# A change to a kernel

A Trainium2 kernel in raw Bass. Each change is traced through the code before it is run; then its result is given, and at the end why.

## The inputs

From the reference program:

~~~python
D_MODEL = 1024
BATCH = 1
SEQ = 256
DEPTH = 2
GRID_W = 64
CTX_LEN = 256
N_EVEN = (DEPTH + 1) // 2
N_ODD = DEPTH // 2
EPS = 1e-6
ROPE_BASE = 10000.0
BLOCK = 128
F_GROUPS = 4
F_GROUP_DIM = 128
F_WIDTH = F_GROUPS * F_GROUP_DIM
MLA_HEADS = 8
MLA_NOPE = 64
MLA_ROPE = 32
MLA_V = 64
MLA_Q_RANK = 384
MLA_KV_RANK = 256
MLA_WIDTH = MLA_HEADS * MLA_V
MLA_SCALE = 1.0 / math.sqrt(MLA_NOPE + MLA_ROPE)
EVEN_SPLITS = (F_WIDTH, F_WIDTH, MLA_Q_RANK, MLA_KV_RANK, MLA_ROPE, MLA_WIDTH)
EVEN_IN = sum(EVEN_SPLITS)
KV_COL0 = 2 * F_WIDTH + MLA_Q_RANK
KV_COL1 = KV_COL0 + MLA_KV_RANK + MLA_ROPE
EVEN_OUT = F_WIDTH + MLA_WIDTH
GQA_HEADS = 16
GQA_KV_HEADS = 4
GQA_GROUP = GQA_HEADS // GQA_KV_HEADS
GQA_HEAD_DIM = 64
WINDOW = 128
GQA_Q = GQA_HEADS * GQA_HEAD_DIM
GQA_KV = GQA_KV_HEADS * GQA_HEAD_DIM
GQA_WIDTH = GQA_Q
GQA_SCALE = 1.0 / math.sqrt(GQA_HEAD_DIM)
ODD_SPLITS = (GQA_Q, GQA_KV, GQA_KV, GQA_WIDTH)
ODD_IN = sum(ODD_SPLITS)
HEAD_DIM = 64
N_BRANCH = 4
def setup_inputs(seed=0):
    out = dict(first_inputs(seed))
    for name, value in second_inputs(seed + 1).items():
        if name != "x":
            out[name + "_2"] = value
    return out
def setup_inputs(seed=0):
    import zlib
    import numpy as np
    out = dict(_drawn_inputs(seed))
    spreads = {}
    factors = {'ctx': 3.235,
     'b_mod': 4.642,
     'norm_g': 8.0,
     'e_q_norm': 8.0,
     'e_w_qb': 4.067,
     'e_kv_norm': 8.0,
     'o_sink': 8.0,
     'b_ada_2': 3.238,
     'pool_scale_2': 24.47,
     'b_up_2': 8.0}
    for name, (base, spread) in spreads.items():
        noise = np.random.default_rng([zlib.crc32(name.encode()), seed]).standard_normal(out[name].shape)
        drawn = base * np.exp(spread * noise) if base else spread * noise
        out[name] = __import__('jax').numpy.asarray(drawn.astype(out[name].dtype))
    for name, factor in factors.items():
        out[name] = (out[name] * factor).astype(out[name].dtype)
    return out
~~~

## The kernel

This version passes the check below. Parts that the changes do not touch are left out, as marked.

~~~python
from contextlib import ExitStack
# ... lines 2 to 7 stand in the diff
AX_X = mybir.AxisListType.X
P = 128
D = 1024
KD = D // P
N = 256
TC = N // P
TALL = 2 * TC
COLS = 512
FW, QR, KVR, ROPE = 512, 384, 256, 32
# ... lines 17 to 19 left out
BW = 256
FH = 4
# ... lines 22 to 38 left out
K_ID, K_ONE, K_CAUSAL, K_WIN, K_ROPE = 0, 128, 256, 384, 512
K_INV = K_ROPE + TC * 96
K_N = K_INV + 8
KE_CH, KE_SEQ = 0, 2 * P
# ... lines 43 to 57 stand in the diff
LAYER_MODS = [("g1", 1, True), ("sh2", 1, False), ("sc2", 1, False), ("g2", 1, True),
              ("next shift", 1, False), ("next scale", 1, False)]
def mod_jobs(mods, c, group):
    _, streams, rows = mods[c]
# ... lines 62 to 64 left out
def first_jobs():
    lo, hi, last = (0, 1, 2, 3), (4, 5, 6, 7), (7,)
    jobs = [(("vec",), last)] + mod_jobs(FIRST_MODS, 0, last) + mod_jobs(FIRST_MODS, 1, last)
# ... lines 68 to 108 left out
    lo, hi = (0, 1, 2, 3), (4, 5, 6, 7)
    jobs = [(("xT", i), lo) for i in range(4)] + [(("cols",), (7,))]
# ... lines 111 to 136 left out
GATES_BESIDE = (0, 1, 2, 3, 7, 8)
# ... lines 138 to 146 left out
        assert name not in place, name
# ... lines 148 to 152 left out
COUNTS = {
    "dve_order": (0, 0), "act_order": (0, 0), "pool_order": (0, 0),
    "xn_ready": (2 * TALL, 2 * TC), "acc_used": (len(FIRST_MODS), len(LAYER_MODS)),
    "tanh_done": (12, 0), "q_lat": (4 + 4, 0), "kpe_ready": (1 + 2, 0), "okv_act": (2, 0),
# ... lines 157 to 162 stand in the diff
    def __init__(self, layer=None):
        self.layer = layer
        self.place = FIRST_PLACE if layer is None else LAYER_PLACE
        self.mods = FIRST_MODS if layer is None else LAYER_MODS
        self.slabs = FIRST_SLABS if layer is None else LAYER_SLABS
    def of(self, before, per, n):
        return n if self.layer is None else self.layer * per + (before + n)
    def at(self, name, n):
        return self.of(*COUNTS[name], n)
# ... lines 172 to 174 left out
    def slab(self, name):
        n = self.slabs.index(name)
        if self.layer is None:
            return n % WSLOTS, n // WSLOTS
        s = (len(FIRST_SLABS) + n) % WSLOTS
# ... lines 180 to 187 stand in the diff
    def section(self, sec, per=0):
        self.sec, self.per = sec, per
        self.start, self.n = self.start + self.n, 0
    def link(self, ins):
        self.n += 1
        ins.then_inc(self.sem, 1)
# ... lines 194 to 200 stand in the diff
        def sb(name, shape, dt=F32, where=ctx):
            return where.enter_context(nc.sbuf_tensor(name, shape, dt))
        def sem(name):
            return ctx.enter_context(nc.semaphore(name))
        bank = [ctx.enter_context(nc.psum_tensor(f"bank{b}", [P, COLS], F32)) for b in range(8)]
# ... lines 206 to 212 stand in the diff
        ctanh = sb("silu_c_tanh", [P, 24])
# ... lines 214 to 229 left out
        ones = kst[:, K_ONE:K_ONE + P]
# ... lines 231 to 233 left out
        even = ExitStack()
# ... lines 235 to 238 left out
        nT = sb("even_latentsT", [P, 5, 2 * N], where=even)
# ... lines 240 to 246 stand in the diff
        fT = C3[:, 0:4 * 2 * N].rearrange("p (k n) -> p k n", k=4)
# ... lines 248 to 279 left out
        otanh = oflat[:, 2 * 2 * COLS:3 * 2 * COLS].rearrange("p (b n) -> p b n", b=2)
# ... lines 281 to 289 stand in the diff
        lrow = sb("layer_rows", [R_N, P], where=hyb)
        lcol = sb("layer_columns", [P, R_N], where=hyb)
# ... lines 292 to 299 stand in the diff
        kT = sb("kT", [P, 4, N], where=hyb)
        vr = sb("v", [P, TC, 8, HD], where=hyb)
        forget = sb("forget", [FH, 6, N], where=hyb)
        prob = sb("prob", [P, 2, 3 * P], where=hyb)
# ... lines 304 to 312 stand in the diff
        cb = xflat[:, TC * (COLS + BW):TC * (COLS + 2 * BW)].rearrange("p (m n) -> p m n", m=2)
# ... lines 314 to 316 left out
        w_full = [sem(f"w_full{s}") for s in range(WSLOTS)]
        w_free = [sem(f"w_free{s}") for s in range(WSLOTS)]
        m_full = [sem(f"m_full{s}") for s in range(2)]
        m_free = [sem(f"m_free{s}") for s in range(2)]
        acc_init = [sem(f"acc_init{s}") for s in range(2)]
        full = [sem(f"bank_full{b}") for b in range(8)]
        free = [sem(f"bank_free{b}") for b in range(8)]
        consts_in, vecs_in, x_in, sink_in, fing_in, kE_in, kH_in, pos_in = (sem(s) for s in (
# ... lines 325 to 327 left out
        S = {name: sem(name) for name in COUNTS}
        def w_slab(name, h, l):
            def cut(w, c0, n, k0, kn):
                return w.rearrange("(k p) n -> p k n", p=P)[:, k0:k0 + kn, c0:c0 + n], kn, n
            def layer(w):
                return w[bass.ds(l, 1)].rearrange("o k n -> (o k) n")
            e, o = t["e_w_in"][0], t["o_w_in"][0]
            split = [0, FW, 2 * FW, 2 * FW + QR, 2 * FW + QR + KVR + ROPE]
            if name in ("fin", "fgate", "qa", "kva", "mgate"):
                i = ("fin", "fgate", "qa", "kva", "mgate").index(name)
                return cut(e, split[i], (FW, FW, QR, KVR + ROPE, FW)[i], 4 * h, 4)
            if name == "qb":
                return cut(t["e_w_qb"][0], 4 * MHD * h, 4 * MHD, 0, 3)
            if name == "kvb":
                return cut(t["e_w_kvb"][0], 0, 2 * COLS, 0, 2)
            if name[:4] in ("eout", "oout"):
                w = t["e_w_out"][0] if name[0] == "e" else t["o_w_out"][0]
                return cut(w, COLS * int(name[4]), COLS, 4 * h, 4)
            if name in ("oq0", "oq1", "okv", "og0", "og1"):
                return cut(o, COLS * ("oq0", "oq1", "okv", "og0", "og1").index(name), COLS, 4 * h, 4)
            if name[:2] == "in":
                return cut(layer(t["w_in_2"]), COLS * int(name[2]), COLS, 4 * h, 4)
            if name == "forget":
                return cut(layer(t["w_in_2"]), FORGET0, FH, 4 * h, 4)
            if name[:4] == "gate":
                return cut(layer(t["w_in_2"]), GATE0 + COLS * int(name[4]), COLS, 4 * h, 4)
            if name[:6] == "branch":
                j = int(name[6])
                w = t["w_branch_2"][bass.ds(l, 1)].rearrange("o b k n -> (o b k) n")
                return cut(w, COLS * (j % 2), COLS, 2 * (j // 2), 2)
            if name[0] == "o":
                return cut(layer(t["w_o_2"]), COLS * int(name[1]), COLS, 4 * h, 4)
            if name[:2] == "up":
                return cut(layer(t["w_up_2"]), COLS * int(name[2]), COLS, 4 * h, 4)
            return cut(layer(t["w_down_2"]), 0, D, 4 * int(name[4]) + 2 * h, 2)
        def w_view(sec, name, h):
# ... lines 364 to 369 stand in the diff
                return t["w_mod"][c // 3], t["b_mod"][c // 3], D * (c % 3)
            at = {"next shift": 0, "next scale": 1, "g1": 2, "sh2": 3, "sc2": 4, "g2": 5}[name]
# ... lines 372 to 378 left out
        def _(sp):
            def load(sec, name, h):
                slot, before = sec.slab((name, h))
                if sec.layer is not None or before > 0:
                    sp.wait_ge(w_free[slot], before)
                src, _, _ = w_slab(name, h, sec.layer)
                sp.dma_start(w_view(sec, name, h), src).then_inc(w_full[slot], 16)
# ... lines 386 to 404 left out
        def _(pool):
            order = Order(pool, S["pool_order"])
            def take_wait(n):
                if sec.layer is not None:
                    pool.tensor_tensor(idle[:, n:n + 1], ones[:, 0:1], ones[:, 0:1], ALU.mult)
            def mod_part(sec, c):
                b = c % 2
# ... lines 412 to 422 stand in the diff
                        pool.wait_ge(m_free[slot], before)
                    take_wait(2 + q)
                    col = c0 + COLS * (q // 2)
                    pool.dma_start(mring[:, slot, :].rearrange("p (k n) -> p k n", k=4),
                                   w.rearrange("(k p) n -> p k n", p=P)[:, 4 * (q % 2):4 * (q % 2) + 4, col:col + COLS]
                                   ).then_inc(m_full[slot], 16)
# ... lines 429 to 432 left out
            with pool.Fori(0, LAYERS) as l:
# ... lines 434 to 436 left out
                def add_terms(j, i):
# ... lines 438 to 441 left out
                    pool.tensor_tensor(merged[:, m:m + 2, :], merged[:, m:m + 2, :],
                                       term[:, i, :].rearrange("p (m n) -> p m n", m=2), ALU.add
                                       ).then_inc(S["merged"], 1)
# ... lines 445 to 456 left out
        def _(pe):
# ... lines 458 to 464 left out
            def track(ins):
                if owed and not last[1]:
                    last[0].then_inc(owed.pop(0), 1)
                last[0], last[1] = ins, False
                return ins
            def product(*args, **kw):
                return track(pe.matmul(*args, **kw))
            def signal(ins, sem):
                assert ins is last[0]
                if last[1]:
                    owed.append(sem)
                else:
                    ins.then_inc(sem, 1)
                    last[1] = True
            def done(ins, job):
                signal(ins, full[sec.bank(job, 0)[0]])
            def copied(job):
                b, n = sec.bank(job, 1)
                pe.wait_ge(free[b], n)
            def pay_owed(job):
                copied(job)
                o = bank[sec.bank(job, 0)[0]]
                while owed:
# ... lines 488 to 498 stand in the diff
                slot, before = sec.chunk(c, 3)
                pe.wait_ge(m_free[slot], before + 1)
                if rows:
# ... lines 502 to 526 stand in the diff
                            done(ins, jobs[m // per])
                    used(ins, *names[h])
            def tokens_out(names, jobs, src, width, c0=0, kn=4, wait=lambda k: None):
                outs = [start(j) for j in jobs]
                nh = len(names)
                for h in range(nh):
                    w = slab(*names[h])
                    for i, o in enumerate(outs):
# ... lines 535 to 541 stand in the diff
                    used(ins, *names[h])
# ... lines 543 to 549 left out
            def turn_x(name, src, k0, n0):
                pe.wait_ge(S["xn_ready"], sec.at("xn_ready", n0))
# ... lines 552 to 559 left out
            def both(h):
                return [(h, 0), (h, 1)]
# ... lines 562 to 744 left out
            for h in range(2):
# ... lines 746 to 757 stand in the diff
                        o = start((name, i))
# ... lines 759 to 762 left out
                        done(ins, (name, i))
# ... lines 764 to 772 stand in the diff
                        for (job, c0, n, tok), o in zip(parts, outs):
# ... lines 774 to 790 stand in the diff
                mixed_tile("in4", [(("fk",), 0, BW, False), (("fv",), BW, BW, True)])
                o = start(("forget",))
# ... lines 793 to 803 stand in the diff
# ... lines 804 to 816 left out
                pe.wait_ge(S["rotated"], sec.at("rotated", 2))
# ... lines 818 to 841 left out
                for a in range(10):
# ... lines 843 to 865 left out
                    if 1 <= a <= 8:
                        b = a - 1
                        pe.wait_ge(S["p_ready"], sec.at("p_ready", b + 1))
# ... lines 869 to 884 left out
                    if a in MODS_BESIDE:
                        reduce_part(MODS_BESIDE.index(a))
# ... lines 887 to 903 stand in the diff
                        downs = {(i, h): start(("down", i, h)) for i in range(TC) for h in range(2)}
                    if j >= 1:
                        d = j - 1
                        pe.wait_ge(S["hdn_ready"], sec.at("hdn_ready", d + 1))
                        for s in range(2):
                            w = slab(f"down{d}", s)
# ... lines 910 to 917 stand in the diff
                            used(ins, f"down{d}", s)
# ... lines 919 to 922 left out
        def _(act):
            sec = Section()
            order = Order(act, S["act_order"])
# ... lines 926 to 936 left out
            def copied(job):
                b, n = sec.bank(job, 1)
                act.wait_ge(free[b], n)
# ... lines 940 to 1037 left out
            for h in range(GH + 2):
# ... lines 1039 to 1048 left out
                if 1 <= h <= GH:
                    a = h - 1
# ... lines 1051 to 1057 stand in the diff
            with act.Fori(0, LAYERS) as l:
# ... lines 1059 to 1064 stand in the diff
                    return layer_row(w)[:, c0:c0 + n].rearrange("o (k p) -> (o k) p", p=P)
                act.dma_start(lrow[R_CB:R_FQ, :], rows_of(t["b_in_2"], BW, 3 * BW)).then_inc(lrow_in, 16)
                act.dma_start(lrow[R_FQ:R_GT, :], rows_of(t["b_in_2"], 7 * BW, 2 * BW)).then_inc(lrow_in, 16)
                act.dma_start(lrow[R_GT:R_UP, :], rows_of(t["b_in_2"], GATE0, 4 * D)).then_inc(lrow_in, 16)
# ... lines 1069 to 1071 left out
                act.dma_start(lrow[R_PS:R_N, :], rows_of(t["pool_scale_2"], 0, BW)).then_inc(lrow_in, 16)
                for b0, c0, n in ((0, 0, 1), (1, 4 * BW, 3), (4, 9 * BW, 1)):
                    act.dma_start(brow[:, b0:b0 + n, :], layer_row(t["b_in_2"])[:, c0:c0 + n * BW].broadcast_to(
                        [P, n * BW]).rearrange("p (b n) -> p b n", b=n)).then_inc(bias_in, 16)
# ... lines 1076 to 1083 left out
                for i, name in enumerate(("ln1_g_2", "ln1_b_2")):
                    act.dma_start(lnrow[:, i, :], layer_row(t[name]).broadcast_to([P, D])).then_inc(ln_in, 16)
                def modulate_u(name, cols):
                    for i in range(4):
# ... lines 1088 to 1097 stand in the diff
                    for m in range(2):
                        ins = act.activation(dst[:, m, :], o[:, N * m:N * m + N], ACT.Identity,
# ... lines 1100 to 1108 stand in the diff
                ins = act.activation(forget[:, 1, :], o[0:FH, 0:N], ACT.Abs, bias=fbias[:, 0:1])
# ... lines 1110 to 1112 left out
                act.activation(forget[:, 3, :], forget[:, 2, :], ACT.Ln, bias=1.0).then_inc(S["forget_act"], 1)
# ... lines 1114 to 1118 left out
                def gate_tanh(j):
                    for i in range(2):
# ... lines 1121 to 1123 left out
                        for m in range(2):
                            c = 4 * j + 2 * i + m
                            ins = act.activation(tanhg[:, i, N * m:N * m + N], o[:, N * m:N * m + N], ACT.Tanh,
                                                 bias=hcol[:, c:c + 1], scale=0.5)
                        release(ins, ("gate", j, i))
                for a in range(10):
                    if a < 8:
                        b = a % 2
                        o = ready(("S", a))
                        act.wait_ge(S["max_ready"], sec.at("max_ready", a + 1))
                        for i in range(TC):
                            c, n = P * i, P * (i + 1)
                            ins = act.activation(prob[:, b, c:c + n], o[:, c:c + n], ACT.Exp,
# ... lines 1137 to 1150 stand in the diff
                copied(("mod", 1))
                copied(("mod", 2))
# ... lines 1153 to 1158 stand in the diff
                            c = R_UP + 4 * j + 2 * i + m
# ... lines 1160 to 1165 stand in the diff
            sec = Section()
            order = Order(dve, S["dve_order"])
# ... lines 1168 to 1175 left out
            def copied(job):
                b, n = sec.bank(job, 1)
                dve.wait_ge(free[b], n)
            def gemv(c, q):
                b = c % 2
                _, streams, _ = sec.mods[c]
# ... lines 1182 to 1193 stand in the diff
                        if k == 3 and v == streams - 1:
                            ins.then_inc(m_free[slot], 1)
                            dve.wait_ge(m_free[slot], before + 1)
                        elif v == streams - 1:
                            link(ins)
            def rsqrt(n, mean_square, scale=1.0, eps=RMS_EPS):
                v, y, s, _ = (nwt[:, i, 0:n] for i in range(4))
# ... lines 1201 to 1353 left out
                    dve.tensor_reduce(negmax[:, b, 2:4], ready(("S", h, 2))[:, :].rearrange("p (i n) -> p i n", i=2),
                                      AX_X, ALU.max, negate=True).then_inc(S["max_ready"], 1)
# ... lines 1356 to 1463 left out
            for part in (TWO_PI_1, TWO_PI_2, TWO_PI_3):
                src = 0 if part == TWO_PI_1 else 2
# ... lines 1466 to 1474 left out
            sin8 = rotary[:, 5, :].rearrange("p (t n) -> p t n", t=TC)
# ... lines 1476 to 1488 stand in the diff
                                            brow[:, b0:b0 + n // BW, :].rearrange("p b n -> p (b n)").unsqueeze(1)
# ... lines 1490 to 1495 stand in the diff
                    for m in range(2):
# ... lines 1497 to 1499 left out
                        else:
                            ins = dve.scalar_tensor_tensor(out=cc[:, m, :], in0=conv[:, m, j:N + j], scalar=w,
# ... lines 1502 to 1507 stand in the diff
                    copied(("mqk", i))
                    part = mqk[:, i, :].rearrange("p (h n) -> p h n", h=8)[:, :, 0:16].rearrange(
                        "p h (s n) -> p h s n", s=2)
                    prods = [rtmp[:, s, :, :].rearrange("p h (s n) -> p h s n", s=2) for s in range(2)]
                    ins = rotate(part, part, cos8[:, i, :], sin8[:, i, :], 8, 8, prods)
# ... lines 1513 to 1518 stand in the diff
                    ins = dve.tensor_scalar(qT[:, 2 + m, :], o[:, N * m:N * m + N],
# ... lines 1520 to 1525 stand in the diff
                link(dve.scalar_tensor_tensor(out=forget[:, 0, :], in0=forget[:, 0, :], scalar=0.0,
# ... lines 1527 to 1541 left out
                def gate_products(j):
                    for i in range(2):
# ... lines 1544 to 1549 left out
                        else:
                            dst = term[:, i, :]
                            if j > 2:
                                dve.wait_ge(S["merged"], sec.at("merged", n - 5))
# ... lines 1554 to 1557 left out
                for a in range(10):
# ... lines 1559 to 1563 left out
                    if a < 8:
# ... lines 1565 to 1567 left out
                        copied(("S", a))
# ... lines 1569 to 1574 stand in the diff
                        o = ready(("PV", g))
                        ins = dve.tensor_copy(yT[:, 2 + g // 2, g % 2, :], o[:, 0:N])
# ... lines 1577 to 1584 stand in the diff
                            o = ready((jobs, h, i) if jobs == "o" else (jobs, i, h))
                            cols = slice(COLS * h, COLS * h + COLS)
# ... lines 1587 to 1606 left out
                    ins.then_inc(S[signal], 1)
                    dve.wait_ge(S[signal], sec.at(signal, 1))
# ... lines 1609 to 1619 stand in the diff
                copied(("mod", 3, 0, 1))
# ... lines 1621 to 1649 left out
    tok, src = np.arange(N)[None, :], np.arange(N)[:, None]
# ... lines 1651 to 1660 left out
def kernel(**inputs):
# ... lines 1662 to 1667 left out
    for name, a in [(n, inputs[n]) for n in _INS] + list(tables().items()):
        a = _np.ascontiguousarray(a)
        arrays[f"in_{name}_dram"] = a
        args[name] = nc.dram_tensor(f"in_{name}_dram", a.shape, _mybir.dt.from_np(a.dtype), kind="ExternalInput").ap()
# ... lines 1672 to 1675 left out
~~~

## The check

Each version is built for the chip and then run in the instruction-level simulator with its race detector on. The run must end, and the outputs must be finite and agree with the reference within bounds. A version can fail by a data race, a semaphore race, a deadlock, NaN or inf, wrong values, a read of memory that it has not written, or a refusal by the build. The simulator fills memory that was never written with NaN and refuses most reads of bytes that still belong to an earlier tile.

## Change 1, to the kernel above

~~~diff
--- before.py
+++ after.py
@@ -2,6 +2,7 @@
 import concourse.bass as bass
 from concourse import mybir
 F32 = mybir.dt.float32
+F32R = mybir.dt.float32r
 I32 = mybir.dt.int32
 ALU = mybir.AluOpType
 ACT = mybir.ActivationFunctionType
@@ -43,15 +44,19 @@
 KE_N = KE_SEQ + TC * 2 * N
 KH_POOL, KH_SEL = 0, TC * 4 * N
 KH_N = KH_SEL + FH * N
-WSLOTS, WCOLS = 6, 4 * COLS
+WSLOTS, WCOLS = 3, 4 * COLS
 def halves(*names):
     return [(name, h) for name in names for h in range(2)]
 FIRST_SLABS = (halves("fin", "fgate", "qa", "kva", "mgate", "qb") + [("kvb", 0)]
                + halves("eout0", "eout1", "oq0", "oq1", "okv", "og0", "og1", "oout0", "oout1"))
 LAYER_SLABS = (halves("in0", "in1", "in2", "in3", "in4", "forget")
                + [s for j in range(8) for s in halves(f"gate{j}") + [(f"branch{j}", 0)]]
-               + halves("o0", "o1") + [s for j in range(8) for s in halves(f"up{j}", f"down{j}")])
+               + halves("o0", "o1", "up0") + [s for j in range(1, 8) for s in halves(f"up{j}", f"down{j - 1}")]
+               + halves("down7"))
 assert len(LAYER_SLABS) % WSLOTS == 0
+SSLOTS = 2
+SPLIT_SLABS = [s for s in LAYER_SLABS if s[0][:6] != "branch"]
+assert len(SPLIT_SLABS) % SSLOTS == 0
 FIRST_MODS = [("shift0", 2, False), ("scale0", 2, False), ("gate0", 2, True),
               ("shift1", 2, False), ("scale1", 2, False), ("gate1", 1, True),
               ("next shift", 1, False), ("next scale", 1, False)]
@@ -157,6 +162,7 @@
     "max_ready": (3 * MH + GH, 8), "exp_done": (GH, 0), "p_ready": (MH + GH, 8),
     "x_out": (1, 1), "cols_ready": (0, 1), "angles_ready": (1, 0), "rotary_ready": (1, 0),
     "ctanh_done": (1, 0), "rotated": (0, 2), "forget_act": (0, 1), "forget_ready": (0, 1),
+    "split_free": (SSLOTS, len(SPLIT_SLABS)), "high_ready": (0, len(SPLIT_SLABS)), "u_ready": (0, 12),
     "conv_ready": (0, 1), "merged": (0, 12), "norm1": (0, 1), "hdn_ready": (0, 8),
 }
 class Section:
@@ -180,8 +186,14 @@
         return s, self.of(len(FIRST_SLABS[s::WSLOTS]), len(LAYER_SLABS) // WSLOTS, n // WSLOTS)
     def chunk(self, c, q):
         return q % 2, self.of(2 * len(FIRST_MODS), 2 * len(LAYER_MODS), 2 * c + q // 2)
-    def part(self, c, n):
-        return self.of(len(FIRST_MODS) // 2, len(LAYER_MODS) // 2, c // 2 + n)
+    def split(self, name):
+        n = SPLIT_SLABS.index(name)
+        return n, n % SSLOTS
+    def biases(self, c):
+        def count(mods, n):
+            return sum(m[1] for m in mods[c % 2:n:2])
+        return self.of(count(FIRST_MODS, len(FIRST_MODS)), count(LAYER_MODS, len(LAYER_MODS)),
+                       count(self.mods, c + 1))
 class Order:
     def __init__(self, eng, sem):
         self.eng, self.sem, self.n, self.start, self.sec = eng, sem, 0, 0, None
@@ -194,7 +206,7 @@
         self.eng.wait_ge(self.sem, self.sec.of(self.start, self.per, self.n))
     def end_layer(self, layer_body=True):
         assert self.n == self.per, f"{self.sem}: {self.n} links in a layer, not {self.per}"
-DVE_LINKS, ACT_LINKS, POOL_LINKS = 155, 1, 6
+DVE_LINKS, ACT_LINKS, POOL_LINKS = 183, 1, 6
 def program(nc, t, out):
     ctx = ExitStack()
     with ctx:
@@ -206,7 +218,7 @@
         kst = sb("constants", [P, K_N])
         wring = sb("weight_ring", [P, WSLOTS, WCOLS])
         mring = sb("modulation_ring", [P, 2, 4 * COLS])
-        acc = sb("modulation_sums", [P, 2, 2, D])
+        acc0 = sb("modulation_sums", [P, 2, D])
         x = sb("x", [P, TALL, D])
         vcol = sb("vector_columns", [P, V_N])
         ccol = sb("silu_c_columns", [P, 24])
@@ -240,7 +252,9 @@
         ev = sb("even_v", [P, TALL, MH * NOPE], where=even)
         eyT = sb("even_yT", [P, 8, 2 * N], where=even)
         kE = sb("even_constants", [P, KE_N], where=even)
+        acc1 = sb("modulation_sums_of_context", [P, 2, D], where=even)
         even.close()
+        acc = [acc0, acc1]
         A3, B3, C3, E3 = (v[:, :] for v in (bigA, bigB, bigC, bigE))
         xn_e = A3.rearrange("p (t n) -> p t n", t=TALL)
         hT_e = B3.rearrange("p (k n) -> p k n", k=KD)
@@ -281,9 +295,11 @@
         otmp = oflat[:, 2 * 2 * COLS:3 * 2 * COLS].rearrange("p (b n) -> p b n", b=2)
         fing = oflat[:, 3 * 2 * COLS:4 * 2 * COLS]
         hyb = ExitStack()
-        kH = sb("hybrid_constants", [P, KH_N], where=hyb)
         xn = sb("xn", [P, TC, D], where=hyb)
-        uT = sb("uT", [P, KD, N], where=hyb)
+        whigh = sb("weights_high", [P, SSLOTS, WCOLS], F32R, where=hyb)
+        wlow = sb("weights_low", [P, SSLOTS, WCOLS], F32R, where=hyb)
+        uhigh = sb("uT_high", [P, KD, N], F32R, where=hyb)
+        ulow = sb("uT_low", [P, KD, N], F32R, where=hyb)
         merged = sb("mergedT", [P, KD, N], where=hyb)
         lnrow = sb("norm_rows", [P, 2, D], where=hyb)
         brow = sb("bias_rows", [P, 5, BW], where=hyb)
@@ -292,8 +308,6 @@
         hcol = sb("halved_gate_bias", [P, 32], where=hyb)
         fbias = sb("forget_bias", [FH, 1], where=hyb)
         wpool = sb("pool_weights", [P, 2, P], where=hyb)
-        cc = sb("conv_c", [P, 2, N], where=hyb)
-        chh = sb("conv_h", [P, 2, N], where=hyb)
         conv = sb("conv_v", [P, 2, N + 2], where=hyb)
         pooled = sb("pooledT", [P, 2, N], where=hyb)
         qT = sb("qT", [P, 4, N], where=hyb)
@@ -304,9 +318,16 @@
         probT = sb("probT", [P, 2, 3 * P], where=hyb)
         tanhg = sb("gate_tanh", [P, 2, COLS], where=hyb)
         term = sb("branch_terms", [P, 2, COLS], where=hyb)
-        hdn = sb("hidden", [P, 2, 4, N], where=hyb)
         rtmp = sb("rotary_products", [P, 2, 8, 16], where=hyb)
+        mlp = ExitStack()
+        hhigh = sb("hidden_high", [P, 2, 4, N], F32R, where=mlp)
+        hlow = sb("hidden_low", [P, 2, 4, N], F32R, where=mlp)
+        mlp.close()
+        kH = sb("hybrid_constants", [P, KH_N], where=hyb)
         hyb.close()
+        chh, cc = (term[:, i, :].rearrange("p (m n) -> p m n", m=2) for i in range(2))
+        whole = merged
+        hdn = merged[:, :, :].rearrange("p (b i) n -> p b i n", b=2)
         xflat = xn[:, :, :].rearrange("p t n -> p (t n)")
         mqk = xflat[:, 0:TC * COLS].rearrange("p (t n) -> p t n", t=TC)
         pin = xflat[:, TC * COLS:TC * COLS + TC * BW].rearrange("p (t n) -> p t n", t=TC)
@@ -364,6 +385,10 @@
             slot = sec.slab((name, h))[0]
             _, kn, n = w_slab(name, h, 0)
             return wring[:, slot, 0:kn * n].rearrange("p (k n) -> p k n", k=kn)
+        def split_view(sec, name, h):
+            slot = sec.split((name, h))[1]
+            _, kn, n = w_slab(name, h, 0)
+            return [ring[:, slot, 0:kn * n].rearrange("p (k n) -> p k n", k=kn) for ring in (whigh, wlow)]
         def mod_source(sec, c):
             name = sec.mods[c][0]
             if sec.layer is None and c < 6:
@@ -412,11 +437,11 @@
                 if sec.layer is not None or c >= 2:
                     pool.wait_ge(S["acc_used"], sec.at("acc_used", c - 1))
                 take_wait(0)
-                order.link(pool.memset(acc[:, b, :, :], 0.0))
                 w, bias, c0 = mod_source(sec, c)
-                take_wait(1)
-                pool.dma_start(acc[0:1, b, :, :], bias[c0:c0 + D].unsqueeze(0).unsqueeze(0).broadcast_to([1, 2, D])
-                               ).then_inc(acc_init[b], 16)
+                for v in range(sec.mods[c][1]):
+                    order.link(pool.memset(acc[v][:, b, :], 0.0))
+                    take_wait(1)
+                    pool.dma_start(acc[v][0:1, b, :], bias[c0:c0 + D].unsqueeze(0)).then_inc(acc_init[b], 16)
                 for q in range(4):
                     slot, before = sec.chunk(c, q)
                     if sec.layer is not None or 2 * c + q // 2 > 0:
@@ -488,11 +513,31 @@
                     product(o[:, 0:1], ones, ones[:, 0:1], start=True, stop=True)
                     last[0].then_inc(owed.pop(0), 1)
                     last[1] = True
+            def is_split(name, h):
+                return sec.layer is not None and (name, h) in SPLIT_SLABS
             def slab(name, h):
                 slot, before = sec.slab((name, h))
+                if is_split(name, h):
+                    pe.wait_ge(w_free[slot], before + 1)
+                    return split_view(sec, name, h)
                 pe.wait_ge(w_full[slot], before * 16 + 16)
                 return w_view(sec, name, h)
+            def product_of_parts(o, a, b, start, stop, skip_group_check=False):
+                product(o, a[0], b[0], start=start, stop=False, skip_group_check=skip_group_check)
+                product(o, a[0], b[1], start=False, stop=False, skip_group_check=skip_group_check)
+                return product(o, a[1], b[0], start=False, stop=stop, skip_group_check=skip_group_check)
+            def multiply(o, a, b, **kw):
+                if isinstance(a, list):
+                    return product_of_parts(o, a, b, **kw)
+                return product(o, a, b, **kw)
+            def cut(w, k, c0, n):
+                if isinstance(w, list):
+                    return [part[:, k, c0:c0 + n] for part in w]
+                return w[:, k, c0:c0 + n]
             def used(ins, name, h):
+                if is_split(name, h):
+                    signal(ins, S["split_free"])
+                    return
                 signal(ins, w_free[sec.slab((name, h))[0]])
             def reduce_part(c):
                 _, streams, rows = sec.mods[c]
@@ -502,25 +547,27 @@
                     for v in range(streams):
                         for h in range(2):
                             o = start(("mod", c, v, h))
-                            ins = product(o[:, :], ones, acc[:, c % 2, v, COLS * h:COLS * h + COLS],
+                            ins = product(o[:, :], ones, acc[v][:, c % 2, COLS * h:COLS * h + COLS],
                                             start=True, stop=True)
                             done(ins, ("mod", c, v, h))
                 else:
                     o = start(("mod", c))
                     for v in range(streams):
                         for k in range(KD):
-                            ins = product(o[:, v * KD + k:v * KD + k + 1], acc[:, c % 2, v, P * k:P * k + P],
+                            ins = product(o[:, v * KD + k:v * KD + k + 1], acc[v][:, c % 2, P * k:P * k + P],
                                             ones[:, 0:1], start=True, stop=True)
                     done(ins, ("mod", c))
                 signal(ins, S["acc_used"])
-            def features_out(names, jobs, src, ntok, per, width=P):
+            def features_out(names, jobs, src, ntok, per, width=P, wait=lambda k: None):
                 outs = [start(j) for j in jobs]
                 for h in range(2):
                     w = slab(*names[h])
                     for m in range(len(jobs) * per):
                         o = outs[m // per][0:width, (m % per) * ntok:(m % per + 1) * ntok]
                         for k in range(4):
-                            ins = product(o, w[:, k, m * width:(m + 1) * width], src(4 * h + k),
+                            if m == 0:
+                                wait(4 * h + k)
+                            ins = multiply(o, cut(w, k, m * width, width), src(4 * h + k),
                                             start=(h + k + m % per == 0), stop=(h == 1 and k == 3),
                                             skip_group_check=per > 1)
                         if h == 1 and m % per == per - 1:
@@ -535,7 +582,7 @@
                         for k in range(kn):
                             if i == 0:
                                 wait(kn * h + k)
-                            ins = product(o[:, 0:width], src(kn * h + k, i), w[:, k, c0:c0 + width],
+                            ins = multiply(o[:, 0:width], src(kn * h + k, i), cut(w, k, c0, width),
                                             start=(h == 0 and k == 0), stop=(h == nh - 1 and k == kn - 1))
                         if h == nh - 1:
                             done(ins, jobs[i])
@@ -746,12 +793,17 @@
                 tokens_out(both(f"oout{h}"), [("oout", h, i) for i in range(TC)],
                            lambda k, i: oyT[:, k, P * i:P * i + P], COLS)
             reduce_part(7)
+            owed += [S["split_free"]] * SSLOTS
             pay_owed(("mod", 7))
-            pe.wait_ge(kH_in, 16)
             with pe.Fori(0, LAYERS) as l:
                 sec = Section(l)
-                u = lambda k: uT[:, k, :]
-                ui = lambda k, i: uT[:, k, P * i:P * i + P]
+                u = lambda k: [uhigh[:, k, :], ulow[:, k, :]]
+                ui = lambda k, i: [uhigh[:, k, P * i:P * i + P], ulow[:, k, P * i:P * i + P]]
+                def u_split(n):
+                    def wait(k):
+                        if k % 2 == 0:
+                            pe.wait_ge(S["u_ready"], sec.at("u_ready", 4 * n + k // 2 + 1))
+                    return wait
                 def turn_xn(name, n0):
                     pe.wait_ge(S["xn_ready"], sec.at("xn_ready", n0))
                     for i in range(4):
@@ -764,9 +816,7 @@
                 turn_xn("xT", TC)
                 pe.wait_ge(lrow_in, l * (16 * 6) + 16 * 6)
                 done(turn(start(("cols",))[:, 0:R_N], lrow[:, :], P, rows=R_N), ("cols",))
-                for i in range(4):
-                    copied(("xT", i))
-                def mixed_tile(name, parts):
+                def mixed_tile(name, parts, wait=lambda k: None):
                     outs = [start(p[0]) for p in parts]
                     for h in range(2):
                         w = slab(name, h)
@@ -774,17 +824,19 @@
                             for m in range(2):
                                 for k in range(4):
                                     first, final = h + k == 0, h == 1 and k == 3
+                                    if m == 0 and c0 == 0:
+                                        wait(4 * h + k)
                                     if tok:
-                                        ins = product(o[:, n * m:n * m + n], ui(4 * h + k, m), w[:, k, c0:c0 + n],
+                                        ins = multiply(o[:, n * m:n * m + n], ui(4 * h + k, m), cut(w, k, c0, n),
                                                         start=first and m == 0, stop=final, skip_group_check=True)
                                     else:
-                                        ins = product(o[:, N * m:N * m + N], w[:, k, c0 + P * m:c0 + P * m + P],
+                                        ins = multiply(o[:, N * m:N * m + N], cut(w, k, c0 + P * m, P),
                                                         u(4 * h + k), start=first and m == 0, stop=final,
                                                         skip_group_check=True)
                             if h == 1:
                                 done(ins, job)
                         used(ins, name, h)
-                mixed_tile("in0", [(("pin",), 0, BW, True), (("cb",), BW, BW, False)])
+                mixed_tile("in0", [(("pin",), 0, BW, True), (("cb",), BW, BW, False)], u_split(0))
                 mixed_tile("in1", [(("cc",), 0, BW, False), (("ch",), BW, BW, False)])
                 tokens_out(both("in2"), [("mqk", i) for i in range(TC)], ui, COLS)
                 mixed_tile("in3", [(("mv",), 0, BW, True), (("fq",), BW, BW, False)])
@@ -793,11 +845,12 @@
                 for h in range(2):
                     w = slab("forget", h)
                     for k in range(4):
-                        ins = product(o[0:FH, 0:N], w[:, k, :], u(4 * h + k), start=(h + k == 0),
+                        ins = multiply(o[0:FH, 0:N], cut(w, k, 0, FH), u(4 * h + k), start=(h + k == 0),
                                         stop=(h == 1 and k == 3))
                     if h == 1:
                         done(ins, ("forget",))
                     used(ins, "forget", h)
+                pe.wait_ge(kH_in, l * 16 + 16)
                 copied(("pin",))
                 for m in range(2):
                     o = start(("poolT", m))
@@ -887,17 +940,14 @@
                 gate_tile(6)
                 gate_tile(7)
                 for h in range(2):
-                    if h == 0:
-                        pe.wait_ge(S["merged"], sec.at("merged", 12))
-                    tokens_out(both(f"o{h}"), [("o", h, i) for i in range(TC)],
-                               lambda k, i: merged[:, k, P * i:P * i + P], COLS)
+                    tokens_out(both(f"o{h}"), [("o", h, i) for i in range(TC)], ui, COLS,
+                               wait=u_split(1) if h == 0 else lambda k: None)
                 turn_xn("x2T", 2 * TC)
                 reduce_part(3)
-                for i in range(4):
-                    copied(("x2T", i))
                 for j in range(9):
                     if j < 8:
-                        features_out(both(f"up{j}"), [("up", j, 0), ("up", j, 1)], u, N, 2)
+                        features_out(both(f"up{j}"), [("up", j, 0), ("up", j, 1)], u, N, 2,
+                                     wait=u_split(2) if j == 0 else lambda k: None)
                     if j == 8:
                         reduce_part(5)
                     if j == 1:
@@ -910,8 +960,9 @@
                             for i in range(TC):
                                 for h in range(2):
                                     for k in range(2):
-                                        ins = product(downs[i, h][:, :], hdn[:, d % 2, 2 * s + k, P * i:P * i + P],
-                                                        w[:, k, COLS * h:COLS * h + COLS],
+                                        hid = [part[:, d % 2, 2 * s + k, P * i:P * i + P]
+                                               for part in (hhigh, hlow)]
+                                        ins = multiply(downs[i, h][:, :], hid, cut(w, k, COLS * h, COLS),
                                                         start=(d + s + k == 0), stop=(d == 7 and s + k == 2))
                                     if d == 7 and s == 1:
                                         done(ins, ("down", i, h))
@@ -1051,7 +1102,6 @@
                     o = ready(("OPT", a, 0))
                     copy_out(("OPT", a, 0), oprobT[:, a % 2, 0, :], o[:, :])
             act.wait_ge(S["x_out"], 1)
-            act.dma_start(kH[:, :], t["hybrid_constants"]).then_inc(kH_in, 16)
             act.wait_ge(S["angles_ready"], 1)
             act.activation(rotary[:, 5, :], rotary[:, 2, :], ACT.Sin)
             act.activation(rotary[:, 4, :], rotary[:, 3, :], ACT.Sin).then_inc(S["rotary_ready"], 1)
@@ -1059,6 +1109,17 @@
                 sec = Section(l)
                 order.section(sec, ACT_LINKS)
                 act.wait_ge(S["x_out"], sec.at("x_out", 0))
+                act.dma_start(kH[:, :], t["hybrid_constants"]).then_inc(kH_in, 16)
+                def high(*names):
+                    for name in names:
+                        for h in range(2):
+                            slot, before = sec.slab((name, h))
+                            n, s = sec.split((name, h))
+                            act.wait_ge(w_full[slot], before * 16 + 16)
+                            act.wait_ge(S["split_free"], sec.at("split_free", n + 1 - SSLOTS))
+                            _, kn, cols = w_slab(name, h, 0)
+                            act.activation(whigh[:, s, 0:kn * cols], wring[:, slot, 0:kn * cols], ACT.Copy
+                                           ).then_inc(S["high_ready"], 1)
                 def layer_row(w):
                     return w[bass.ds(l, 1)]
                 def rows_of(w, c0, n):
@@ -1088,10 +1149,12 @@
                         o = ready((name, i))
                         for j in range(2):
                             k = 2 * i + j
-                            ins = act.activation(uT[:, k, :], o[:, N * j:N * j + N], ACT.Identity,
+                            ins = act.activation(whole[:, k, :], o[:, N * j:N * j + N], ACT.Identity,
                                                  bias=cols[:, 0, k:k + 1], scale=cols[:, 1, k:k + 1])
                         release(ins, (name, i))
+                high("in0")
                 modulate_u("xT", mcol)
+                high("in1")
                 act.wait_ge(S["cols_ready"], sec.at("cols_ready", 1))
                 def add_columns(job, dst, row):
                     o = ready(job)
@@ -1100,9 +1163,12 @@
                                              bias=lcol[:, row + m:row + m + 1])
                     release(ins, job)
                 add_columns(("cb",), cb, R_CB)
+                high("in2")
                 add_columns(("cc",), cc, R_CB + 2)
                 add_columns(("ch",), chh, R_CB + 4)
+                high("in3", "in4", "forget")
                 add_columns(("fk",), kT[:, 2:4, :], R_FQ + 2)
+                high("gate0")
                 act.wait_ge(bias_in, l * (16 * 4) + 16 * 4)
                 o = ready(("forget",))
                 act.activation(forget[:, 0, :], o[0:FH, 0:N], ACT.Identity, bias=fbias[:, 0:1])
@@ -1137,14 +1203,18 @@
                                                  bias=negmax[:, b, i:i + 1], accum_out=esum[:, b, i:i + 1])
                         release(ins, ("S", a))
                     if a in GATES_BESIDE:
+                        high(f"gate{GATES_BESIDE.index(a) + 1}")
                         gate_tanh(GATES_BESIDE.index(a))
                     if 1 <= a <= 8:
                         o = ready(("PT", a - 1))
                         copy_out(("PT", a - 1), probT[:, (a - 1) % 2, :], o[:, 0:3 * P])
                     if a == MODS_BESIDE[0]:
                         gate_rows(0, [grow1], scale=0.5)
+                high("gate7")
                 gate_tanh(6)
+                high("o0")
                 gate_tanh(7)
+                high("o1", "up0")
                 act.wait_ge(S["norm1"], sec.at("norm1", 1))
                 for i, name in enumerate(("ln2_g_2", "ln2_b_2")):
                     act.dma_start(lnrow[:, i, :], layer_row(t[name]).broadcast_to([P, D])).then_inc(ln_in, 16)
@@ -1153,6 +1223,7 @@
                 modulate_u("x2T", mcol2)
                 gate_rows(3, [grow1])
                 for j in range(8):
+                    high(f"down{j - 1}" if j > 0 else "up1")
                     for i in range(2):
                         o = ready(("up", j, i))
                         for m in range(2):
@@ -1160,6 +1231,8 @@
                             ins = act.activation(hdn[:, j % 2, 2 * i + m, :], o[:, N * m:N * m + N], ACT.Relu,
                                                  bias=lcol[:, c:c + 1])
                         release(ins, ("up", j, i))
+                    if j > 0:
+                        high(f"up{j + 1}" if j < 7 else "down7")
                 order.end_layer()
         @block.vector
         def _(dve):
@@ -1182,12 +1255,12 @@
                 slot, before = sec.chunk(c, q)
                 dve.wait_ge(m_full[slot], before * 16 + 16)
                 if q == 0:
-                    dve.wait_ge(acc_init[b], sec.part(c, 0) * 16 + 16)
+                    dve.wait_ge(acc_init[b], sec.biases(c) * 16)
                 first_block = sec.layer is None and c < 6
                 w = mring[:, slot, :].rearrange("p (k n) -> p k n", k=4)
                 for k in range(4):
                     for v in range(streams):
-                        a = acc[:, b, v, COLS * (q // 2):COLS * (q // 2) + COLS]
+                        a = acc[v][:, b, COLS * (q // 2):COLS * (q // 2) + COLS]
                         col = (V_C + 8 * v if first_block else V_C2) + 4 * (q % 2) + k
                         ins = dve.scalar_tensor_tensor(out=a, in0=w[:, k, :], scalar=ccol[:, col:col + 1], in1=a,
                                                        op0=ALU.mult, op1=ALU.add)
@@ -1476,13 +1549,32 @@
             with dve.Fori(0, LAYERS) as l:
                 sec = Section(l)
                 order.section(sec, DVE_LINKS)
+                def low(name, *parts):
+                    for h in parts or range(2):
+                        slot, _ = sec.slab((name, h))
+                        n, s = sec.split((name, h))
+                        dve.wait_ge(S["high_ready"], sec.at("high_ready", n + 1))
+                        _, kn, cols = w_slab(name, h, 0)
+                        dve.tensor_tensor(wlow[:, s, 0:kn * cols], wring[:, slot, 0:kn * cols],
+                                          whigh[:, s, 0:kn * cols].bitcast(F32), ALU.subtract
+                                          ).then_inc(w_free[slot], 1)
+                def split_u(i):
+                    src, hi, lo = (v[:, 2 * i:2 * i + 2, :] for v in (whole, uhigh, ulow))
+                    link(dve.tensor_copy(hi, src))
+                    dve.tensor_tensor(lo, src, hi.bitcast(F32), ALU.subtract).then_inc(S["u_ready"], 1)
                 norm_x(xn, TC, False, LN_EPS)
+                low("in0")
+                for i in range(4):
+                    copied(("xT", i))
+                    split_u(i)
+                low("in1", 0)
                 o = ready(("cols",))
                 ins = dve.tensor_copy(lcol[:, :], o[:, 0:R_N])
                 release(ins, ("cols",))
                 copied(("cols",))
                 dve.tensor_scalar(hcol[:, :], lcol[:, R_GT:R_UP], 0.5, None, ALU.mult).then_inc(S["cols_ready"], 1)
                 dve.wait_ge(bias_in, l * (16 * 4) + 16 * 4)
+                low("in1", 1)
                 def add_rows(job, dst, b0, nt, n):
                     o = ready(job)
                     ins = dve.tensor_tensor(dst, o[:, 0:nt * n].rearrange("p (t n) -> p t n", t=nt),
@@ -1490,6 +1582,7 @@
                                             .broadcast_to([P, nt, n]), ALU.add)
                     release(ins, job)
                 add_rows(("pin",), pin, 0, TC, BW)
+                low("in2")
                 copied(("ch",))
                 link(dve.tensor_tensor(conv[:, :, 2:N + 2], cc[:, :, :], chh[:, :, :], ALU.mult))
                 for j in range(3):
@@ -1502,6 +1595,7 @@
                                                            in1=cc[:, m, :], op0=ALU.mult, op1=ALU.add)
                     link(ins)
                 dve.tensor_tensor(yT[:, 1, :, :], cb, cc[:, :, :], ALU.mult).then_inc(S["conv_ready"], 1)
+                low("in3")
                 gemv(0, 0)
                 for i in range(TC):
                     add_rows(("mqk", i), mqk[:, i:i + 1, :], 1, 1, COLS)
@@ -1513,6 +1607,7 @@
                     ins.then_inc(S["rotated"], 1)
                     dve.wait_ge(S["rotated"], sec.at("rotated", i + 1))
                 gemv(0, 1)
+                low("in4")
                 add_rows(("mv",), vr[:, :, 0:4, :].rearrange("p t h n -> p t (h n)"), 3, TC, BW)
                 o = ready(("fq",))
                 for m in range(2):
@@ -1520,6 +1615,8 @@
                                             lcol[:, R_FQ + m:R_FQ + m + 1], HEAD_SCALE, ALU.add, ALU.mult)
                 release(ins, ("fq",))
                 gemv(0, 2)
+                low("forget")
+                low("gate0")
                 add_rows(("fv",), vr[:, :, 4:8, :].rearrange("p t h n -> p t (h n)"), 4, TC, BW)
                 gemv(0, 3)
                 dve.wait_ge(S["forget_act"], sec.at("forget_act", 1))
@@ -1569,6 +1666,7 @@
                         link(dve.reciprocal(rsum[:, b, 0:TC], esum[:, b, 0:TC]))
                         normalise([prob[:, b, 0:P], prob[:, b, P:3 * P]], a)
                     if a in GATES_BESIDE:
+                        low(f"gate{GATES_BESIDE.index(a) + 1}")
                         gate_products(GATES_BESIDE.index(a))
                     if a >= 3 and a % 2 == 1:
                         g = (a - 3) // 2
@@ -1577,8 +1675,15 @@
                         release(ins, ("PV", g))
                     if a in MODS_BESIDE[1:]:
                         mod_columns(MODS_BESIDE.index(a), mcol2, MODS_BESIDE.index(a) - 1)
+                low("gate7")
                 gate_products(6)
+                low("o0")
                 gate_products(7)
+                for i in range(4):
+                    dve.wait_ge(S["merged"], sec.at("merged", 8 + i + 1))
+                    split_u(i)
+                low("o1")
+                low("up0", 0)
                 def residual(jobs, rows_in, signal):
                     for h in range(2):
                         for i in range(TC):
@@ -1609,11 +1714,20 @@
                 copied(("mod", 0, 0, 1))
                 residual("o", l * 64 + 32, "norm1")
                 norm_x(xn, TC, False, LN_EPS)
+                low("up0", 1)
+                for i in range(4):
+                    copied(("x2T", i))
+                    split_u(i)
                 for j in range(8):
                     gemv(4 + j // 4, j % 4)
+                    low(f"down{j - 1}" if j > 0 else "up1")
                     copied(("up", j, 1))
-                    hid = hdn[:, j % 2, :, :]
-                    dve.tensor_tensor(hid, hid, hid, ALU.mult).then_inc(S["hdn_ready"], 1)
+                    hid, hi, lo = (v[:, j % 2, :, :] for v in (hdn, hhigh, hlow))
+                    link(dve.tensor_tensor(hid, hid, hid, ALU.mult))
+                    link(dve.tensor_copy(hi, hid))
+                    dve.tensor_tensor(lo, hid, hi.bitcast(F32), ALU.subtract).then_inc(S["hdn_ready"], 1)
+                    if j > 0:
+                        low(f"up{j + 1}" if j < 7 else "down7")
                     if j == 6:
                         mod_columns(4, mcol, 0)
                 mod_columns(5, mcol, 1)
~~~

### Trace

1. Hunks in order.
- F32R name; `WSLOTS` 6 to 3; `LAYER_SLABS` puts up{j} before down{j-1}; `SSLOTS = 2`, `SPLIT_SLABS` without branches.
- New counters `split_free`, `high_ready`, `u_ready`; `split`; `biases` replaces `part`; `DVE_LINKS` 155 to 183.
- `acc` becomes `acc0` plus `acc1` in the even stack. `whigh`, `wlow`, `uhigh`, `ulow`, `hhigh`, `hlow` are new; `kH` sits over the hidden pair; `cc`, `chh` alias `term`; `whole`, `hdn` alias `merged`.
- Pool: memset and bias DMA per stream.
- PE: three products per split multiply, `w_free` as ready flag, `split_free` on use, `u_split` waits, `kH_in` per layer.
- ACT: `high` copies, per-layer `kH` load. DVE: `low`, `split_u`, hidden split.

2. Counts. `LAYER_SLABS`: 12 + 24 + 6 + 28 + 2 = 72, divisible by 3. Less 8 branches, 64, divisible by 2. New DVE links: `split_u` runs 12 times with one link, the hidden loop has 2 x 8 = 16, total 28; 155 + 28 = 183. `u_ready` is 12 per layer, and three groups of four match.

3. Space. Persistent: ring -24 KiB, sums -8 KiB. Hybrid: removed kH 12288, uT 8192, cc and chh 4096, hdn 8192, total 32768 bytes; added 32768 (weights) + 16384 (u) + 16384 (hidden pair; kH's 12288 fits over it) = 65536. Net hybrid +32768, persistent -32768: zero in total. The even stack gains 8192 above a base 32768 lower. No new peak appears.

4. Does `acc_init` count right with two DMAs? For b = 0 the first-block streams are 2, 2, 2, 1 = 7; for b = 1 they are 2, 2, 1, 1 = 6. The wait is for 16 times the full running sum, so an early DMA's increments cannot meet it alone. A layer adds 3 per b, as `biases` has it. All layer mods have one stream, so `acc1` is untouched once hybrid buffers live there.

5. Slab order across engines. ACT `high`: in0 ... gate7, o0, o1, up0, up1, then down0, up2, ..., down6, down7. DVE `low` and PE follow the same sequence. Slab n writes slot n % 2 after `split_free` reaches 2 + n - 1, so n = 0 needs 1 and n = 1 needs 2. `owed += [S["split_free"]] * SSLOTS` with `pay_owed` supplies both. In a later layer n = 0 needs 64 more, which is the previous layer's slab 62.

6. Can `w_free` mislead PE? A split slab is freed only by DVE's `low`, after `high_ready`; PE waits `before + 1`. A branch slab is freed by PE. The next increment on a slot needs a new load, which itself waits for the earlier one, so one wait cannot be met by two causes. Overwriting `whigh` needs PE's use, and PE had waited for DVE's subtract, so DVE's read of `whigh` is also behind.

7. Deadlock through owed signals. At h = 1, `done` then `used` lands on one instruction, so `split_free` is paid on the next unsignalled product. For in1, slab 3 needs in0's second release, paid by in1's first half, which needs slab 2 lowered. DVE runs `low("in1", 0)` separately before `low("in1", 1)`, so the chain advances. up0's second half (33) needs o1's second release, paid by the work after o1, namely the x2T turns. Those need `norm_x`, and DVE does `low("up0", 0)`, residual, `norm_x`, then `low("up0", 1)`. That closes the loop.

8. MLP trips. j = 0: ACT's `high("up1")` slab 35 waits for up0 h1, paid by up1's first product, while ACT has not yet released up0. This needs up1 in banks other than up0's; the bank table is not printed. j = 1: down0 h1 waits for up1 h1, paid by down0's first product after `hdn_ready` 1, which DVE gave at j = 0. Middle trips repeat this; at j = 7 down7 waits for down6, whose releases attach directly. Similar bank assumptions hold for mqk against cc and ch, poolT against fv and forget, and branch against gate.

9. `merged` as `whole`. ACT writes it, DVE reads it after `copied(("xT", i))`, and PE waits all four `u_ready` before in0's products finish; gate terms overwrite it later. For the o stage, `merged` 9 to 12 cover row pairs 0 to 3 if `add_terms` runs in pair order (its lines are partly out), replacing PE's removed wait. Overwriting `uhigh` then is safe if `gate_products(7)` awaits gate 7's tanh, as its role implies. x2T reuses `whole` after PE passed `u_ready` 8.

10. `hdn` over `merged`. ACT's first relu follows up0's full, hence `u_ready` 12, so `split_u` has finished reading. For trip j, PE passed `hdn_ready` j - 1 before up j, so DVE finished with hdn slot j - 2. DVE writes `hhigh` after `copied(("up", j, 1))`, which is behind down j - 2 in PE order; the Trainium skill states that MATMULs start and complete in program order. Closed.

11. `kH` over `hhigh`. ACT reloads after `x_out`, which presumably follows the down residual; PE waits `l * 16 + 16` before poolT, and DVE writes `hhigh` only after up0. `cc` and `chh` in `term`: the preceding layer's pool reads ended by `merged` 12, which DVE awaited; ACT writes after `x_out`.

12. Operands. `split_u` and the hidden split link the rounded copy before the subtract, answering the skill's warning that same-engine read-after-write is unsafe without a semaphore. Every F32R operand is written as F32R by ACT or DVE. Moving widths are 256 or 512. In `product_of_parts` only the first product carries `start`, so the group clears once, as the skill's PSUM page requires. Dropping low times low costs only a second-order term. The skill does not give F32R's mantissa width or rules against a 4-column stationary.

13. Weighing. No printed line yields a fault. The riskiest access is `high`'s write into the two-slot ring with owed releases, closed by `S["split_free"]` at n + 1 - SSLOTS and the split `low` calls. The residual risk is a deadlock through the unprinted bank table, then a build rule on F32R. The forecast is that it passes.

Verdict before the run: it passes the check (chance of passing: 70 in 100).

### Result

The version passed the check.

## Why change 1 passed

A near version deadlocked:

~~~text
DeadlockException: Deadlock detected!
simulate(): machine quiescent with 42 timeline(s) still parked — deadlock:
  core 0 I-10302: parked on SemWait { wait: SyncWait { sync_type: semaphore, id: 103, ant_name: Some("w_free0"), wait_mode: sem_ge_reg, wait_value: None, wait_reg: Some("SP_tmp_160") }, receive_overhead_ns: 0 }
  core 0 I-10426: parked on SemWait { wait: SyncWait { sync_type: semaphore, id: 155, ant_name: Some("cols_ready"), wait_mode: sem_ge_reg, wait_value: None, wait_reg: Some("Activation_tmp_6448") }, receive_overhead_ns: 4 }
[cut]
~~~

From that version to this one:

~~~diff
--- before.py
+++ after.py
@@ -1155,4 +1155,5 @@
                 high("in0")
                 modulate_u("xT", mcol)
+                high("in1")
                 act.wait_ge(S["cols_ready"], sec.at("cols_ready", 1))
                 def add_columns(job, dst, row):
@@ -1162,5 +1163,4 @@
                                              bias=lcol[:, row + m:row + m + 1])
                     release(ins, job)
-                high("in1")
                 add_columns(("cb",), cb, R_CB)
                 high("in2")
~~~

The tightest place is the start of a layer. DVE runs `low("in1", 0)`, which waits for `high_ready` of slab 2, before the `tensor_scalar` that raises `cols_ready`. ACT must therefore run `high("in1")` before `act.wait_ge(S["cols_ready"], ...)`, and this version does.

The near version put `high("in1")` after that wait. ACT then waits for DVE's `cols_ready`, and DVE waits for ACT's `high_ready`, which is a cycle on every schedule. The message agrees: one instruction is parked on `cols_ready` through an Activation register. The other, parked on `w_free0` through an SP register, is a consequence. `FIRST_SLABS` has 31 entries and 31 % 3 = 1, so layer slab 2 (in1, h = 0) lies in slot 0. SP likely waits there to load slab 5 over it. DVE's own wait is not in the printed part, so that half is read from the code.

The early `high("in1")` does not stall either. Slab 3 needs `split_free` 4 in layer 0, hence in0's second release. That release is owed until in1's products start, and these need, besides free banks (the bank table is not printed), only slab 2, which `low("in1", 0)` frees before DVE turns to the columns. The rule comes from the code's waits and each engine's instruction order; the message shows ACT's side of it.

The trace in hindsight. Step 7 decided it: it saw the owed release of in0 and the split `low("in1", 0)` and `low("in1", 1)`. It closed only the PE and DVE half, though. It never set `high("in1")` against ACT's `cols_ready` wait, where the near version deadlocked. Its slab numbers recount correctly, as do step 3's 32768 bytes and step 4's 7 and 6. Step 8 rested on the unprinted bank table, step 9 on partly printed `add_terms` and the gate lines, and step 11 on where `x_out` is raised. The pass settles those for the simulator, and also that the build accepts the F32R operands, the 4-column stationary included. Behaviour on a chip is not run.

To carry over. When a ring's fill is split between two engines that also signal each other by other semaphores, write both engines' instruction orders side by side and check that each fill step precedes any wait whose signal the partner raises only after consuming that step.
